# A change to a kernel

A Trainium2 kernel in Tile. Each change is traced through the code before it is run; then its result is given, and at the end why.

## The inputs

From the reference program:

~~~python
D_MODEL = 1024
BATCH = 1
SEQ = 512
DEPTH = 2
GRID_W = 64
CTX_LEN = 256
QBLK = 128
ROPE_THETA = 10000.0
NORM_EPS = 1e-6
N_BRANCH = 4
BRANCH_W = D_MODEL // 4
SGU_CHUNK = 128
SGU_GROUPS = 4
MLA_HEADS = 4
MLA_Q_RANK = D_MODEL // 4
MLA_KV_RANK = D_MODEL // 8
MLA_NOPE = 64
MLA_ROPE = 32
MLA_V = BRANCH_W // MLA_HEADS
CONV_W = 3
GQA_HEADS = 4
GQA_KV_HEADS = 2
GQA_HEAD_DIM = BRANCH_W // GQA_HEADS
N_GROUPS = 4
EXPERTS_PER_GROUP = 8
N_EXPERTS = N_GROUPS * EXPERTS_PER_GROUP
TOP_K = 2
D_EXPERT = D_MODEL // 4
MOE_BLK = 128
SPLIT_SIZES = (BRANCH_W, BRANCH_W,
               MLA_Q_RANK, MLA_KV_RANK, MLA_ROPE,
               BRANCH_W, BRANCH_W, BRANCH_W,
               GQA_HEADS * GQA_HEAD_DIM, GQA_KV_HEADS * GQA_HEAD_DIM, GQA_KV_HEADS * GQA_HEAD_DIM)
D_IN = sum(SPLIT_SIZES)
kernel_name = 'hybrid_gated_mixers_hmoe_dit'
_drawn_inputs = setup_inputs
def setup_inputs(seed: int = 0) -> dict:
    key = jax.random.key(seed)
    ks = iter(jax.random.split(key, 40))
    D = D_MODEL
    L = DEPTH
    def nrm(shape, scale):
        return jax.random.normal(next(ks), shape, jnp.float32) * scale
    def gain(shape):
        return 1.0 + nrm(shape, 0.02)
    return {
        'x': nrm((BATCH, SEQ, D), 1.0),
        'c': nrm((BATCH, D), 1.0),
        'ctx': nrm((BATCH, CTX_LEN, D), 1.0),
        'c_ctx': nrm((D,), 1.0),
        'w_ada': nrm((L, D, 6 * D), 0.5 * D ** -0.5),
        'b_ada': nrm((L, 6 * D), 0.02),
        'w_in': nrm((L, D, D_IN), D ** -0.5),
        'sgu_gain': gain((L, BRANCH_W)),
        'w_sgu': nrm((L, SGU_GROUPS, SGU_CHUNK, SGU_CHUNK), SGU_CHUNK ** -0.5),
        'b_sgu': gain((L, SGU_GROUPS, SGU_CHUNK)),
        'mla_q_gain': gain((L, MLA_Q_RANK)),
        'w_uq': nrm((L, MLA_Q_RANK, MLA_HEADS * (MLA_NOPE + MLA_ROPE)), MLA_Q_RANK ** -0.5),
        'mla_kv_gain': gain((L, MLA_KV_RANK)),
        'w_ukv': nrm((L, MLA_KV_RANK, MLA_HEADS * (MLA_NOPE + MLA_V)), MLA_KV_RANK ** -0.5),
        'w_conv': nrm((L, CONV_W, BRANCH_W), CONV_W ** -0.5),
        'gqa_q_gain': gain((L, GQA_HEAD_DIM)),
        'gqa_k_gain': gain((L, GQA_HEAD_DIM)),
        'w_gate': nrm((L, N_BRANCH, D, D), D ** -0.5),
        'b_gate': nrm((L, N_BRANCH, D), 0.02),
        'w_branch': nrm((L, N_BRANCH, BRANCH_W, D), BRANCH_W ** -0.5),
        'w_out': nrm((L, D, D), D ** -0.5),
        'w_group_router': nrm((L, D, N_GROUPS), D ** -0.5),
        'b_group_router': nrm((L, N_GROUPS), 0.01),
        'w_expert_router': nrm((L, D, N_EXPERTS), D ** -0.5),
        'b_expert_router': nrm((L, N_EXPERTS), 0.01),
        'w_expert_gate_up': nrm((L, N_EXPERTS, D, 2 * D_EXPERT), D ** -0.5),
        'w_expert_down': nrm((L, N_EXPERTS, D_EXPERT, D), D_EXPERT ** -0.5),
        'final_gain': gain((D,)),
    }
def setup_inputs(seed=0):
    import zlib
    import numpy as np
    out = dict(_drawn_inputs(seed))
    spreads = {}
    factors = {'ctx': 3.55,
     'sgu_gain': 8.0,
     'b_sgu': 7.095,
     'mla_q_gain': 8.0,
     'mla_kv_gain': 8.0,
     'gqa_q_gain': 8.0,
     'gqa_k_gain': 8.0,
     'b_gate': 8.0,
     'b_group_router': 5.569,
     'b_expert_router': 6.176,
     'final_gain': 3.12}
    for name, (base, spread) in spreads.items():
        noise = np.random.default_rng([zlib.crc32(name.encode()), seed]).standard_normal(out[name].shape)
        drawn = base * np.exp(spread * noise) if base else spread * noise
        out[name] = jnp.asarray(drawn.astype(out[name].dtype))
    for name, factor in factors.items():
        out[name] = (out[name] * factor).astype(out[name].dtype)
    return out
~~~

## The kernel

This version passes the check below. Parts that the changes do not touch are left out, as marked.

~~~python
import math
from contextlib import ExitStack
import concourse.bass as bass
import concourse.tile as tile
from concourse import mybir
from concourse._compat import with_exitstack
F32 = mybir.dt.float32
F32R = mybir.dt.float32r
F16 = mybir.dt.float16
I32 = mybir.dt.int32
U32 = mybir.dt.uint32
AF = mybir.ActivationFunctionType
# ... lines 13 to 15 left out
DRAM = bass.MemoryType.DRAM
D = 1024
P = 128
NCTX = 256
NLAT = 512
NTOK = 768
KT = D // P
EPS = 1e-6
NE = 32
# ... lines 25 to 27 left out
NSL = 64
FIRST = (0, 8, 16, 24, 1)
HEAVY = (12, 10)
RG = (4, 3)
RX = (4, 6)
@with_exitstack
def backbone(ctx: ExitStack, tc: tile.TileContext, x, c, ctx_in, c_ctx, w_ada, b_ada, w_in, sgu_gain, w_sgu,
# ... lines 35 to 38 left out
    in_order = set()
    class Engine:
        def __init__(self, e, name):
            self.e, self.name = e, name
        def __getattr__(self, op):
            f = getattr(self.e, op)
            def issue(*a, **k):
                ins = f(*a, **k)
# ... lines 47 to 50 left out
    V, S, T, G = (Engine(e, n) for e, n in ((nc.vector, "V"), (nc.scalar, "S"), (nc.tensor, "T"), (nc.gpsimd, "G")))
    dma = nc.sync.dma_start
    dmag = nc.gpsimd.dma_start
    def pool(name, side, bufs=1):
        return tc.tile_pool(name=name, bufs=bufs, side=side, reuse_waits="tile")
# ... lines 56 to 74 left out
    def faster(g, n):
        for j, _ in enumerate(g):
            if j % n == n - 1:
                yield
    def once(g):
        g()
        yield
    cst = ctx.enter_context(pool("cst", "left"))
    dram = ctx.enter_context(tc.tile_pool(name="dram", bufs=1, space=DRAM))
    def tap(name, ap):
        if dbg is not None and name in dbg:
# ... lines 86 to 95 stand in the diff
    V.memset(ones1, 1.0)
    onesm = cst.tile([P, 2, P], F32, name="onesm")
    V.memset(onesm[:, 0, :], 1.0 / 256)
    V.memset(onesm[:, 1, :], 1.0 / 128)
    epst = cst.tile([P, 1], F32, name="epst")
    V.memset(epst, EPS)
    trih = cst.tile([P, P], F16, name="trih")
    oneh = cst.tile([P, P], F16, name="oneh")
    V.memset(oneh, 1.0)
    ada_d = dram.tile([2, 2, 6 * D], F32, name="ada_d")
# ... lines 106 to 112 stand in the diff
    def split(hi, lo, src, scale=None, e=None):
        if scale is None:
            S.copy(hi, src)
            (e or V).tensor_tensor(out=lo, in0=src, in1=hi.bitcast(F32), op=ALU.subtract)
        else:
            S.mul(hi, src, scale)
            V.scalar_tensor_tensor(out=lo, in0=src, scalar=scale, in1=hi.bitcast(F32), op0=ALU.mult,
                                   op1=ALU.subtract)
    def mm3(o, l, r, first, last):
        T.matmul(o, l[1], r[0], start=first, stop=False)
        T.matmul(o, l[0], r[1], start=False, stop=False)
        T.matmul(o, l[0], r[0], start=False, stop=last)
    def rsqrt_steps(pl, src, n, scale, tag, rows=P, muls=()):
        r = pl.tile([P, rows], F32, tag=tag + "r", bufs=2 if rows < 8 else 1, name="rs_r")[:, 0:n]
        t = pl.tile([P, rows], F32, tag=tag + "t", bufs=2 if rows < 8 else 1, name="rs_t")[:, 0:n]
        S.activation(r, src, AF.Abs_reciprocal_sqrt, bias=epst, scale=float(scale))
        yield
        V.scalar_tensor_tensor(out=t, in0=src, scalar=EPS / scale, in1=r, op0=ALU.add, op1=ALU.mult)
        V.scalar_tensor_tensor(out=t, in0=t, scalar=-0.5 * scale, in1=r, op0=ALU.mult, op1=ALU.mult)
        for m in muls:
            V.tensor_tensor(out=m, in0=m, in1=r, op=ALU.mult)
        for m in muls or (r,):
            V.scalar_tensor_tensor(out=m, in0=t, scalar=1.5, in1=m, op0=ALU.add, op1=ALU.mult)
        yield r
# ... lines 137 to 148 left out
        S.activation(th, cr, AF.Tanh, scale=0.5)
        V.scalar_tensor_tensor(out=th, in0=th, scalar=1.0, in1=cr, op0=ALU.add, op1=ALU.mult)
        V.tensor_scalar(out=th, in0=th, scalar1=0.5, scalar2=None, op0=ALU.mult)
        pt = ps("ax")
# ... lines 153 to 171 left out
        pt = ps("ax")[:, 0:P]
# ... lines 173 to 180 left out
    def ada_group(l, g, pl, ps, tag, first=None):
# ... lines 182 to 193 left out
        V.tensor_tensor(out=a, in0=pa, in1=bt, op=ALU.add)
# ... lines 195 to 209 left out
    def norm_tile(pl, src, tag, jk):
        ss = pl.tile([P, 1], F32, tag=tag + "ss", bufs=2, name="ss")
        S.activation(jk, src, AF.Square, accum_out=ss)
        return rsqrt(pl, ss, 1, 1.0 / D, tag, 1)
    def norm_first(pl, ps, hnh, hnl, first):
        xT = pl.tile([P, KT, NTOK], F32, name="xT0")
# ... lines 216 to 221 left out
            xt = pl.tile([P, D], F32, tag="xn", bufs=2, name="xn")
# ... lines 223 to 229 left out
        for _ in range(5):
# ... lines 231 to 233 left out
        for _ in ag:
            pass
        for k in range(KT):
            for i, (c0, n) in ((1, CTXC), (0, LATC)):
                o, sc, sh = xT[:, k, c0:c0 + n], modT[0][:, i, 1, k:k + 1], modT[0][:, i, 0, k:k + 1]
                if k % 2:
                    S.activation(o, o, AF.Identity, bias=sh, scale=sc)
                else:
                    V.tensor_scalar(out=o, in0=o, scalar1=sc, scalar2=sh, op0=ALU.mult, op1=ALU.add)
            if k < 2:
                yield
            split(hnh[:, k, :], hnl[:, k, :], xT[:, k, :], e=G if k in (2, 5) else V)
        in_order.clear()
    def norm1(l, pl, ps, order, early, get, hnh, hnl):
        xn, hs_, rs = {}, {}, {}
        junk = pl.tile([P, D], F32, name="junk")
# ... lines 250 to 262 stand in the diff
            pt = ps()
            for a in range(2):
                for b in range(2):
                    k = 2 * k2 + a
                    T.transpose(pt[:, (2 * a + b) * P:(2 * a + b + 1) * P], xn[t + b][:, k * P:(k + 1) * P], ident)
            m = pl.tile([P, 2, 256], F32, tag="xm", bufs=3, name="xm")
            for a in range(2):
# ... lines 270 to 274 left out
                else:
                    S.activation(m[:, a, :], pt[:, 256 * a:256 * a + 256], AF.Identity, bias=sh, scale=sc)
            yield
            ks, cs = slice(2 * k2, 2 * k2 + 2), slice(t * P, t * P + 256)
            if k2 % 2:
                split(hnh[:, ks, cs], hnl[:, ks, cs], m)
            else:
                V.tensor_copy(hnh[:, ks, cs], m)
# ... lines 283 to 303 stand in the diff
                next(rs[t])
# ... lines 305 to 318 stand in the diff
    def mixer(l, sl, sr, get_hs, hs_done, first_raw=()):
        q0 = 0 if l == 0 else NCTX
        nq = NTOK - q0
        chq = [CTXC, LATC] if l == 0 else [LATC]
        cha = [CTXC, LATC]
        vt = vecT[l]
        hnp = ExitStack()
        hp = hnp.enter_context(pool(f"hn{l}", sl))
        hnh = hp.tile([P, KT, NTOK], F32R, name=f"hnh{l}")
        hnl = hp.tile([P, KT, NTOK], F32R, name=f"hnl{l}")
        ys, rings = ExitStack(), ExitStack()
        def open_right():
            yp = ys.enter_context(pool(f"y{l}", sr))
            yt = yp.tile([P, 2, 2, nq], F32, name=f"y_{l}")
# ... lines 333 to 336 left out
            w = rp.tile([P, 2048], F32, tag="raw", bufs=2, name="raw_in").rearrange("p (k f) -> p k f", k=KT)
            dma(w[:, :, 0:n], w_in[l, :, c0:c0 + n].rearrange("(k p) f -> p k f", p=P))
            return w
        def wtile(p_, m=P, bufs=2):
# ... lines 341 to 348 left out
        if l == 0:
            nf = norm_first(n1p, b, hnh, hnl, prepare(n1p, b))
# ... lines 351 to 393 left out
        order = [0, 256, 1184, 1440, 928, 1696, 512, 768, 1952]
        width = {768: 160}
        raws = dict(zip(order[2 * l:], first_raw))
# ... lines 397 to 440 left out
        ws = ap.tile([P, 4, P], F32, name="ws")
# ... lines 442 to 540 left out
        ws_ = [prep(job) for job in acj[:2 + 2 * l]]
# ... lines 542 to 571 left out
        def wk(n, tag, bufs=1, p_=tw):
            return p_.tile([P, 256 if tag == "mq0" else NLAT], F32, tag=tag, bufs=bufs, name=tag)[:, 0:n]
        def wpair(n, nm, p_=tp):
            return tuple(p_.tile([P, n], F32R, name=f"{nm}{x_}{l}") for x_ in "hl")
        def scaled(o, n, gain, tag, bufs):
            qg = wk(n, tag, bufs)
            S.activation(qg, o, AF.Copy, scale=gain)
            sq = wk(n, "sq", 2)
            S.activation(sq, o, AF.Square)
            return qg, sq
# ... lines 582 to 681 left out
        uqr = rp.tile([P, 2048], F32, tag="raw", bufs=2, name="raw_uq")
# ... lines 683 to 685 left out
        uqf = rp.tile([P, 2048], F32, tag="raw", bufs=2, name="uqf")[:, 0:1024]
# ... lines 687 to 699 left out
        for s_ in range(2):
# ... lines 701 to 766 left out
        pairs = [(lambda: gqa_pair(0), d_values, y32[3][:, 0, :]),
                 (lambda: gqa_pair(1), d_values, y32[3][:, 1, :]),
                 (lambda: mla_ready(0), b_values(0), y32[1][:, 0, :]),
                 (lambda: mla_ready(1), b_values(1), y32[1][:, 1, :])]
# ... lines 771 to 831 left out
        def units():
# ... lines 833 to 882 left out
        b = Banks(f"pg{l}", pj=3, pb=3, pa=1)
        gts, gw = ExitStack(), ExitStack()
        mp_ = gts.enter_context(pool(f"ms{l}", sr))
        npair = nq // 256
        mring = mp_.ring(npair * 8192)
        mf = [[mring.tile([P, 256], F32, name=f"mf{j}_{ft}_{l}") for ft in range(KT)] for j in range(npair)]
        ms = []
        mlo = [mp_.tile([P, KT, 256], F32R, tag=f"mlo{j}", bufs=1, name=f"mlo{j}_{l}") for j in range(npair)]
# ... lines 891 to 902 stand in the diff
        seq = [(bi, i, ft) for bi, i in enumerate((0, 2, 3, 1)) for ft in range(KT)]
        cur, ycs = {}, {}
        yr = {i: [y32[i][:, j, :] for j in range(2)] for i in (1, 3)}
        def gate_weights(n_):
            if n_ == len(seq):
                wr = gp.tile([P, 2048], F32, tag="raw", bufs=RG[l], name="raw_o").rearrange("p (k f) -> p k f", k=KT)
                dma(wr, w_out[l, :, 0:256].rearrange("(k p) f -> p k f", p=P))
                for k4 in range(2):
                    ks = slice(4 * k4, 4 * k4 + 4)
                    split(wA[0][:, ks, :], wA[1][:, ks, :], wr[:, ks, :])
# ... lines 913 to 917 left out
            if f == 0:
                wr = gp.tile([P, 2048], F32, tag="raw", bufs=RG[l], name="raw_g").rearrange("p (k f) -> p k f", k=KT)
                fs = slice(256 * f2, 256 * f2 + 256)
# ... lines 921 to 941 left out
        for n_, (bi, i, ft) in enumerate(seq):
# ... lines 943 to 980 left out
        for _ in ex:
# ... lines 982 to 989 left out
        for j in range(npair):
            raw_m.append(lambda: mring.tile([P, 2048], F32, name="raw_m"))
            raw_m.append(lambda j=j: mp_.tile([P, 2048], F32, tag=f"mlo{j}", bufs=1, name="raw_l"))
        raw_w = [lambda x_=x_: mp_.tile([P, 2048], F32, tag="woA" + x_, bufs=1, name="raw_a") for x_ in "hl"]
        return (ms, mlo, wA, y32, raw_m[:-2] + raw_w + raw_m[-2:]), done
    def post(l, sl, sr, mixed, ms_done, res_src):
        mh, ml, wA, y32, later = mixed
        t0 = 0 if l == 0 else 2
        nt = 6 - t0
        ntok = nt * P
        st = ExitStack()
        pp = st.enter_context(pool(f"post{l}", sl))
        hs = pp.tile([P, nt, D], F32, name=f"hs{l}")
        raws = {}
        rx = [pp.tile([P, 2048], F32, name=f"rx{j}_{l}") for j in range(RX[l])]
        lastp = ExitStack()
        slots_w = rx[3:] + rx[:3] + later + [lambda j=j: state["late"].tile([P, 2048], F32, name=f"late{j}_{l}")
                                             for j in range(4)]
        state = {}
        nh = HEAVY[l]
        units = [(p_,) for p_ in range(len(FIRST))]
        single = [(p_,) for p_ in range(len(FIRST), nh)]
        pairs = [(p_, p_ + 1) for p_ in range(nh, NE, 2)]
        a_ = 0
        for j, pr_ in enumerate(pairs):
            units.append(pr_)
            while a_ < len(single) and (a_ + 1) * len(pairs) <= (j + 1) * len(single):
                units.append(single[a_])
# ... lines 1018 to 1031 stand in the diff
            if callable(slots_w[s_]):
                slots_w[s_] = slots_w[s_]()
            r = slots_w[s_]
            raws[p_, i] = r.rearrange("p (k f) -> p k f", k=4 if i < 2 else 2)
            src = gu[512 * i:512 * i + 512, :] if i < 2 else dn
            dma(raws[p_, i], src.rearrange("(p k) f -> p k f", p=P))
        o, orr, rts = ExitStack(), ExitStack(), ExitStack()
        rr = rts.enter_context(pool(f"route{l}", sr))
        op = o.enter_context(pool(f"op{l}", sl))
        rp = orr.enter_context(pool(f"oring{l}", sr))
        b = Banks(f"po{l}", po=3, tr=2, r=1, rk=1, ix=1)
# ... lines 1043 to 1047 left out
        ws = [wA, wB, wA, wB]
# ... lines 1049 to 1053 left out
        yf = y32["t"].rearrange("p i j q -> p (i j q)")
# ... lines 1055 to 1080 left out
        def prefetch(n):
            for _ in range(n):
                if rest:
                    p_, i = rest.pop(0)
                    if p_ < len(FIRST):
                        load(p_, i, w_gu[l, FIRST[p_]], w_dn[l, FIRST[p_]])
                        continue
                    if p_ not in regs:
                        regs[p_] = nc.values_load(eid[0:1, p_:p_ + 1], engines=[mybir.EngineType.SP], min_val=0,
                                                  max_val=NE - 1)
                    load(p_, i, *(w[l, bass.ds(regs[p_], 1)].rearrange("o d f -> (o d) f") for w in (w_gu, w_dn)))
        prefetch(RX[l] - 3)
        lg = rr.tile([P, nt, 40], F32, name=f"lg{l}")
        V.memset(lg[:, :, 4:8], 0.0)
# ... lines 1095 to 1103 stand in the diff
        gm = rr.tile([P, nt], F32, name=f"gm{l}")
        half = nt // 2
        before = rr.tile([P, NE], F16, name=f"before{l}")
        V.memset(before, 0.0)
        Ms = []
        for a in range(2):
            Ms.append(rr.tile([P, half + 1, NE], F16, name=f"M{a}{l}"))
            V.memset(Ms[a][:, half, :], 0.0)
        pix = b("ix")[0:NE, 0:P]
        def first_hot(oh, mx, src, tag):
            sh = list(src.shape)
# ... lines 1115 to 1132 left out
        def route(a):
            ts = slice(a * half, (a + 1) * half)
# ... lines 1135 to 1151 left out
            second = first_hot(eh[:, 1], mx[:, 1], l2, "e")
# ... lines 1153 to 1158 left out
            for _ in second:
                yield
            V.tensor_tensor(out=oh4[:, 1], in0=ehg[1], in1=gb, op=ALU.mult)
            M = Ms[a]
            V.tensor_tensor(out=M[:, 0:half, :], in0=oh[:, 0], in1=oh[:, 1], op=ALU.add)
            yield
            pr = b("rk")[:, 0:(half + 1) * NE].rearrange("p (t e) -> p t e", e=NE)
            T.matmul(pr, oneh, before[:, None, :].to_broadcast([P, half + 1, NE]), start=True, stop=False)
            for t in range(half):
                T.matmul(pr[:, t + 1:half + 1, :], oneh, M[:, t:t + 1, :].to_broadcast([P, half - t, NE]), start=False,
                         stop=False)
# ... lines 1170 to 1176 stand in the diff
                V.tensor_tensor(out=t32[:, c_], in0=oh[:, c_], in1=pr[:, 0:half, :], op=ALU.mult)
            V.reduce_sum(rk[:, :, ts], t32, axis=AX.X)
            if a == 0:
                V.tensor_tensor(out=before, in0=M[:, 0, :], in1=M[:, 1, :], op=ALU.add)
                for t in range(2, half):
                    V.tensor_tensor(out=before, in0=before, in1=M[:, t, :], op=ALU.add)
            yield
            R_ = rr.tile([P, 2, half, P], F16, tag="R", bufs=1, name="R_")
            for c_ in range(2):
                V.tensor_tensor(out=R_[:, c_], in0=iot[:, None, :].to_broadcast([P, half, P]),
                                in1=rk[:, c_, ts, None].to_broadcast([P, half, P]), op=ALU.is_equal)
# ... lines 1188 to 1193 left out
            kr, kd, ec = (rr.tile([NE, n], F32, name=f"k{x_}{l}") for x_, n in (("r", NE), ("d", NE), ("c", 4)))
            V.tensor_tensor(out=kr, in0=pr[0:NE, half, :], in1=keyb, op=ALU.add)
            V.tensor_tensor(out=kd, in0=kr, in1=ident[0:NE, 0:NE], op=ALU.mult)
            V.reduce_sum(ec[:, 0:1], kd, axis=AX.X)
            V.tensor_scalar(out=kd, in0=kr, scalar1=ec[:, 0:1], scalar2=None, op0=ALU.is_gt)
            V.reduce_sum(rank, kd, axis=AX.X)
            V.tensor_scalar(out=perm, in0=iot[0:NE, 0:NE], scalar1=rank, scalar2=None, op0=ALU.is_equal)
            ps = rr.tile([NE, P], F32, name=f"pixs{l}")
# ... lines 1202 to 1213 stand in the diff
            cn = rr.tile([1, 4], F32, name=f"cn{l}")
            V.reduce_max(cn[:, 0:1], pe[:, NE:NE + nh], axis=AX.X)
            V.reduce_max(cn[:, 1:2], pe[:, NE + nh:2 * NE], axis=AX.X)
            V.tensor_scalar(out=cn[:, 0:1], in0=cn[:, 0:1], scalar1=-float(P), scalar2=0.0, op0=ALU.add, op1=ALU.max)
            V.tensor_scalar(out=cn[:, 1:2], in0=cn[:, 1:2], scalar1=-float(NSL), scalar2=0.0, op0=ALU.add, op1=ALU.max)
            V.tensor_tensor(out=cn[:, 2:3], in0=cn[:, 0:1], in1=cn[:, 1:2], op=ALU.add)
            V.tensor_copy(cni, cn[:, 2:3])
        def placed(pt, ps):
            T.matmul(pt[:, 0:nh], ps, perm[:, 0:nh], start=True, stop=True)
# ... lines 1223 to 1232 left out
        def choice_weights():
            vc = rr.tile([P, 2, nt], F32, name=f"vc{l}")
            l8 = rr.tile([P, nt, 8], F32, name=f"l8{l}")
            for a in range(2):
                ts = slice(a * half, (a + 1) * half)
# ... lines 1238 to 1245 left out
            pg = softmax_exp(lg[:, :, 0:4], gm, 4, f"gs{l}")
# ... lines 1247 to 1259 left out
        def router_sets():
# ... lines 1261 to 1269 left out
            for i in sets:
# ... lines 1271 to 1275 left out
                ts = tmp[:, 640:676]
# ... lines 1277 to 1281 left out
                ws = rp.tile([P, KT, 36], F32, name=f"wrs{i}_{l}")
# ... lines 1283 to 1298 left out
        def norm2(t, i):
# ... lines 1300 to 1315 left out
            for a in range(2):
                fs = slice(512 * a, 512 * a + 512)
# ... lines 1318 to 1321 left out
        order = [(qr, t) for qr in range(2) for t in range(nt)] + [(2, 0)]
# ... lines 1323 to 1325 left out
        early = {}
        def product(qr, t, ks):
            if 0 in ks:
                early[qr, t] = b("po")[:, 0:256]
            for k in ks:
                ts = slice(t % 2 * P, t % 2 * P + P)
# ... lines 1332 to 1335 left out
        for qr, t in order:
# ... lines 1337 to 1339 left out
            fs = slice(256 * qr, 256 * qr + 256)
# ... lines 1341 to 1362 left out
        state["late"] = lastp.enter_context(pool(f"late{l}", sl))
        wv = state["wv"] = state["late"].tile([P, 2, nt, NE], F32, name=f"wv{l}")
        in_order.add("V")
        for _ in route(1):
            pass
        in_order.clear()
        prefetch(len(slots_w) - len(thirds) + len(rest))
# ... lines 1370 to 1381 stand in the diff
        return R_
    def slots(pl, rk, vt_, wv, nt, b):
        pi, pw = b("ax")[:, 0:NE], b("h")[:, 0:NE]
        for c_ in range(2):
            for t in range(nt):
# ... lines 1387 to 1403 stand in the diff
        mp = mo.enter_context(pool(f"moe{l}", sr))
        b = Banks(f"pm{l}", tr=2, gu=2, h=1, y=1, ax=1)
        xgs = [yf[:, j * D:(j + 1) * D] for j in range(yf.shape[1] // D)]
        while len(xgs) < 3:
            xgs.append(mp.tile([P, D], F32, name=f"xg{len(xgs)}_{l}"))
            G.memset(xgs[-1], 0.0)
        def col(v, u):
            return v[:, column(u):column(u) + 1]
        def gather(xg, ig):
            G.indirect_dma_start(out=xg, out_offset=None, in_=hn_d[l],
                                 in_offset=bass.IndirectOffsetOnAxis(ap=ig, axis=0),
                                 bounds_check=ntok - 1, oob_is_err=False)
        def sides(u):
            return [(u[0], slice(0, P))] if len(u) == 1 else [(p_, slice(64 * h, 64 * h + 64)) for h, p_ in enumerate(u)]
        def transposed(xg):
            xT = mp.tile([P, KT, P], F32, tag="xT", bufs=2, name="xT")
# ... lines 1420 to 1426 left out
        def up(pg, xT, u, i):
            for k in range(4):
                for p_, rs_ in sides(u):
                    T.matmul(pg[rs_, :], xT[:, 4 * i + k, rs_], raws[p_, i][:, k, :], start=(i + k == 0),
                             stop=(i == 1 and k == 3))
        def hidden(pg):
            h = mp.tile([P, DE], F32, tag="h", bufs=2, name="h")
            S.activation(h, pg[:, 0:DE], AF.Tanh, scale=0.5)
            V.scalar_tensor_tensor(out=h, in0=h, scalar=1.0, in1=pg[:, 0:DE], op0=ALU.add, op1=ALU.mult)
            V.tensor_tensor(out=h, in0=pg[:, DE:2 * DE], in1=h, op=ALU.mult)
            return h
        def hidden_t(h):
            pt = b("h")[:, 0:DE]
            hk = h.rearrange("s (p k) -> s k p", k=2)
            for k in range(2):
                T.transpose(pt[:, k * P:(k + 1) * P], hk[:, k, :], ident)
            hT = mp.tile([P, 2, P], F32, tag="hT", bufs=2, name="hT")
            S.mul(hT, pt.rearrange("p (k q) -> p k q", k=2), 0.5)
            return hT
        def down(py, hT, u):
            for k in range(2):
                for a in range(2):
# ... lines 1449 to 1476 stand in the diff
            V.tensor_scalar(out=cap, in0=rank.to_broadcast([NE, P]), scalar1=nh - 0.5, scalar2=float(P - NSL),
                            op0=ALU.is_lt, op1=ALU.mult)
            V.tensor_scalar(out=cap, in0=cap, scalar1=float(NSL), scalar2=None, op0=ALU.add)
            pc = b("ax")[:, 0:NE]
            T.matmul(pc, cap, ident[0:NE, 0:NE], start=True, stop=True)
            ct = mp.tile([P, nt, NE], F32, name="ct")
            for c_ in range(2):
                V.scalar_tensor_tensor(out=ct, in0=vv[:, c_], scalar=0.0,
                                       in1=pc[:, None, :].to_broadcast([P, nt, NE]), op0=ALU.is_gt, op1=ALU.mult)
# ... lines 1486 to 1494 stand in the diff
                             w_dn[l, bass.ds(e, 1)].rearrange("o d f -> (o d) f"))
                    gather(xgs[0], igo)
                    xT = transposed(xgs[0])
                    pg = b("gu")
                    for i in range(2):
                        up(pg, xT, (0,), i)
# ... lines 1501 to 1509 stand in the diff
            pw = b("ax")[0:NE, 0:P]
            for c_ in range(2):
                for t in range(nt):
                    T.matmul(pw, wv[:, c_, t, :], hits(mp, rk, c_, t, "Rw", F32), start=(c_ == 0 and t == 0),
                             stop=(c_ == 1 and t == nt - 1))
            pws = mp.tile([NE, P], F32, name=f"pws{l}")
            S.copy(pws, pw)
# ... lines 1517 to 1522 stand in the diff
                extra["fg"] = rx[1][:, 0:D]
                dma(extra["fg"], bcast(final_gain, 0, D))
                return
            for i in range(2):
                extra["g1"].append(rx[0][:, i * D:(i + 1) * D])
                dma(extra["g1"][i], bcast(ada_d[0, i], 5 * D, D))
            extra["raw"] = [r.rearrange("p (k f) -> p k f", k=KT) for r in rx[1:3]]
            for i in range(2):
                dma(extra["raw"][i], w_in[1, :, 256 * i:256 * i + 256].rearrange("(k p) f -> p k f", p=P))
        def consumed(n):
            prefetch(n)
            before, used["n"] = used["n"], used["n"] + n
# ... lines 1535 to 1548 stand in the diff
                hT = hidden_t(h_prev)
# ... lines 1550 to 1588 stand in the diff
    if stop == "mix0":
        ms_done()
        return
    hs, w, st0, ro = post(0, "left", "right", ms, ms_done, first)
    extra = moe(0, "right", hs, ro, 6)
# ... lines 1594 to 1605 stand in the diff
        cb.close()
# ... lines 1607 to 1647 stand in the diff
    m[:, 256:384] = i[:, None] % 32 == i[None, :] % 32
# ... lines 1649 to 1654 stand in the diff
    m[:, 656:688], m[0:NE, 688], m[0:NE, 689] = key[None, :], key, np.arange(NE)
    def table(rot):
        nf = rot // 4
        fr = np.float32(10000.0) ** (-np.arange(nf, dtype=np.float32) / np.float32(nf))
        t = np.arange(NLAT)
        row, col = (t // 64).astype(np.float32), (t % 64).astype(np.float32)
        a = np.concatenate([row[:, None] * fr, col[:, None] * fr], -1)
        a = np.concatenate([np.zeros((NCTX, rot // 2), np.float32), a], 0)
        return np.cos(a).T.astype(np.float32), np.sin(a).T.astype(np.float32)
    r = np.ones((P, 4, NTOK), np.float32)
# ... lines 1665 to 1675 left out
def kernel(**inputs):
# ... lines 1677 to 1685 left out
    for name, a in given.items():
        a = _np.ascontiguousarray(a)
        arrays[f"in_{name}_dram"] = a
        args.append(nc.dram_tensor(f"in_{name}_dram", a.shape, _mybir.dt.from_np(a.dtype), kind="ExternalInput").ap())
    for i, (shape, dtype) in enumerate(_OUTS):
        dt = _mybir.dt.from_np(_np.dtype(dtype))
        args.append(nc.dram_tensor(f"out_{i}_dram", shape, dt, kind="ExternalOutput").ap())
# ... lines 1693 to 1697 left out
~~~

## The check

Each version is built for the chip and then run in the instruction-level simulator with its race detector on. The run must end, and the outputs must be finite and agree with the reference within bounds. A version can fail by a data race, a semaphore race, a deadlock, NaN or inf, wrong values, a read of memory that it has not written, or a refusal by the build. The simulator fills memory that was never written with NaN and refuses most reads of bytes that still belong to an earlier tile. Tile gives a tile its slot at its first write; tiles of one tag take their slots in the order in which the code first writes them, while other ready work may be reordered; a deadlock over slots is found when the kernel is built.

## Change 1, to the kernel above

~~~diff
--- before.py
+++ after.py
@@ -86,10 +86,10 @@
             dmag(dbg[name], ap)
     def bcast(src, off, n, parts=P):
         return bass.AP(tensor=src.tensor, offset=src.offset + off, ap=[[0, parts], [1, n]])
-    mats = cst.tile([P, 5 * P + 56], F32, name="mats")
+    mats = cst.tile([P, 5 * P + 60], F32, name="mats")
     ident, tri = mats[:, 0:128], mats[:, 128:256]
     dup, bd, iot = mats[:, 256:384], mats[:, 384:512], mats[:, 512:640]
-    tokid = mats[:, 640:646]
+    tokid = [[mats[:, 640:646], mats[:, 690:696]], [mats[:, 640:646], mats[:, 696:700]]]
     iot8m = mats[:, 648:656]
     keyb, keyc, eidc = mats[0:NE, 656:688], mats[0:NE, 688:689], mats[0:NE, 689:690]
     ones1 = cst.tile([P, P], F32, name="ones1")
@@ -106,7 +106,7 @@
     hs_d = dram.tile([NTOK, D], F32, name="hs_d")
     hn_d = [dram.tile([(NTOK, NLAT)[l], D], F32, name=f"hn_d{l}") for l in range(2)]
     yac_d = [dram.tile([2, P, 2, (NTOK, NLAT)[l]], F32, name=f"yac_d{l}") for l in range(2)]
-    y_d = [dram.tile([(NTOK, NLAT)[l], D], F32, name=f"y_d{l}") for l in range(2)]
+    y_d = [dram.tile([2 * (NTOK, NLAT)[l], D], F32, name=f"y_d{l}") for l in range(2)]
     sT = cst.tile([P, KT, 32], F32, name="sT")
     vecT = [cst.tile([P, 64], F32, name=f"vecT{l}") for l in range(2)]
     modT = [cst.tile([P, 2, 2, KT], F32, name=f"modT{l}") for l in range(2)]
@@ -250,13 +250,14 @@
         S.activation(junk[:, 0:1], epst, AF.Abs_reciprocal_sqrt)
         def summed(t):
             if t not in hs_:
-                hs_[t] = get(t)
+                hs_[t] = get(t, ps)
             ss = pl.tile([P, 1], F32, tag="n1ss", bufs=3, name="ss")
             S.activation(junk, hs_[t], AF.Square, accum_out=ss)
             rs[t] = rsqrt_steps(pl, ss, 1, 1.0 / D, "n1", 1)
         def scaled(t):
             r = next(rs[t])
-            xn[t] = pl.tile([P, D], F32, tag="xn", bufs=3, name="xn")
+            late_ = t in order[4:]
+            xn[t] = pl.tile([P, D], F32, tag="xc" if late_ else "xn", bufs=2 if late_ else 3, name="xn")
             V.tensor_scalar(out=xn[t], in0=hs_[t], scalar1=r, scalar2=None, op0=ALU.mult)
         def turned(t, k2):
             i = 1 if t < 2 else 0
@@ -283,21 +284,19 @@
                 V.tensor_tensor(out=hnl[:, ks, cs], in0=m, in1=hnh[:, ks, cs].bitcast(F32), op=ALU.subtract)
         in_order.update("VS")
         a, b_, c_, d_ = order[:4]
-        for t in order[:4]:
+        for t in (a, b_):
             early(t)
-        for t in order[4:]:
-            early(t)
-            hs_[t] = get(t, pl.tile([P, D], F32, name=f"hc{t}"), G)
-        for t in (a, b_):
             summed(t)
             next(rs[t])
         scaled(a)
         scaled(b_)
         ta, tb = ([turned(t, k2) for k2 in range(KT // 2)] for t in (a, c_))
-        for e in "A0 A1 A0 A2 A1 s2 A3 A2 r2 s3 A3 r3 x2 x3 B0 B1 B0 B2 B1 B3 B2 B3".split():
+        for e in "A0 e2 A1 A0 A2 A1 s2 A3 A2 r2 e3 A3 s3 r3 x2 x3 B0 B1 B0 B2 B1 B3 B2 B3".split():
             k, t = int(e[1]), order[int(e[1])]
             if e[0] in "AB":
                 next((ta if e[0] == "A" else tb)[k], None)
+            elif e[0] == "e":
+                early(t)
             elif e[0] == "s":
                 summed(t)
             elif e[0] == "r":
@@ -305,14 +304,13 @@
             else:
                 scaled(t)
         for t in order[4:]:
+            early(t)
             summed(t)
         for t in order[4:]:
             next(rs[t])
+            scaled(t)
         in_order.clear()
         yield
-        for t in order[4:]:
-            scaled(t)
-            yield
         for k2 in range(KT // 2):
             yield from turned(order[4], k2)
             yield
@@ -891,12 +889,6 @@
         wA = tuple(mp_.tile([P, KT, 256], F32R, tag="woA" + x_, bufs=1, name=f"woA{x_}{l}") for x_ in "hl")
         gp = gw.enter_context(pool(f"g{l}", sl))
         def extras():
-            if l == 0:
-                zero = gp.tile([P, 2048], F32, tag="raw", bufs=RG[l], name="zero")
-                G.memset(zero, 0.0)
-                for j in range(NTOK // 256):
-                    dma(y_d[0][256 * j:256 * j + 256, :].rearrange("(p a) f -> p (a f)", a=2), zero)
-                yield
             for a in ([(0, 1), (0, 2), (1, 0), (1, 1), (1, 2)] if l == 0 else []):
                 yield from ada_group(*a, gp, b, "raw")
         ex = extras()
@@ -1018,14 +1010,13 @@
                 a_ += 1
         units += single[a_:]
         nu = len(units)
-        nt_ = nu + len(pairs)
         def column(u):
             return u[0] if len(u) == 1 else nh + (u[0] - nh) // 2
         thirds = []
         for n_, u in enumerate(units):
-            thirds += [(p_, i) for i in range(2) for p_ in u]
-            if n_:
-                thirds += [(p_, 2) for p_ in units[n_ - 1]]
+            own = [(p_, 1) for p_ in u]
+            before_ = [(p_, 2) for p_ in units[n_ - 1]] if n_ else []
+            thirds += [(p_, 0) for p_ in u] + (before_ + own if n_ == nu - 1 else own + before_)
         thirds += [(p_, 2) for p_ in units[-1]]
         def load(p_, i, gu, dn):
             s_ = thirds.index((p_, i)) % len(slots_w)
@@ -1095,9 +1086,11 @@
         ss = rp.tile([P, nt, 4], F32, name=f"ss2{l}")
         w = pp.tile([P, 2, nt], F32, name=f"w_{l}")
         rk = pp.tile([P, 2, nt], F32, name=f"rk{l}")
-        vv = pp.tile([P, 2, nt, NE], F16, name=f"vv{l}")
+        vvs = pp.tile([P, nt * NE], F32, name=f"vv{l}")
+        vv = vvs.bitcast(F16).rearrange("p (c t e) -> p c t e", c=2, e=NE)
         cni = pp.tile([1, 1], I32, name=f"cni{l}")
-        ix = pp.tile([P, nt_], I32, name=f"ix{l}")
+        ix = pp.tile([P, nu], I32, name=f"ix{l}")
+        ig = pp.tile([P, nu], I32, name=f"ig{l}")
         ws_ = pp.tile([P, nu], F32, name=f"ws{l}")
         perm = pp.tile([NE, NE], F32, name=f"perm{l}")
         rank = pp.tile([NE, 1], F32, name=f"rank{l}")
@@ -1170,7 +1163,7 @@
             T.matmul(pr, trih, M, start=False, stop=True)
             for c_ in range(2):
                 V.tensor_tensor(out=vv[:, c_, ts], in0=oh[:, c_],
-                                in1=tokid[:, ts, None].to_broadcast([P, half, NE]), op=ALU.mult)
+                                in1=tokid[l][c_][:, ts, None].to_broadcast([P, half, NE]), op=ALU.mult)
             yield
             t32 = rr.tile([P, 2, half, NE], F32, tag="t32", bufs=1, name="t32")
             for c_ in range(2):
@@ -1202,12 +1195,9 @@
             V.tensor_copy(ps, pix)
             pt = b("tr")
             placed(pt, ps)
-            T.matmul(pt[:, nu:nt_], ps, perm[:, nh + 1::2], start=True, stop=True)
             pe = b("r")[0:1, 0:2 * NE]
             T.matmul(pe[:, 0:NE], eidc, perm, start=True, stop=True)
-            f = rr.tile([P, nt_], F32, name="idx_f")
-            V.tensor_scalar(out=f, in0=pt[:, 0:nt_], scalar1=0.0, scalar2=8192.0, op0=ALU.is_equal, op1=ALU.mult)
-            V.scalar_tensor_tensor(out=ix, in0=pt[:, 0:nt_], scalar=-1.0, in1=f, op0=ALU.add, op1=ALU.add)
+            indices(rr, pt[:, 0:nu], ntok, ig, ix)
             V.tensor_copy(eid, pe[:, 0:NE])
             V.tensor_tensor(out=ec[:, 1:2], in0=ec[:, 0:1], in1=keyc, op=ALU.subtract)
             T.matmul(pe[:, NE:2 * NE], ec[:, 1:2], perm, start=True, stop=True)
@@ -1370,12 +1360,19 @@
         choice_weights()
         rts.close()
         b.close()
-        return hs, w, st, (pp, raws, load, prefetch, rx, yf, ms_done, rk, vv, ix, cni, ws_, wv, lastp, units, column,
-                           placed, rank, nh)
+        return hs, w, st, (pp, raws, load, prefetch, rx, slots_w, yf, ms_done, rk, vv, vvs, ix, ig, cni, ws_, wv, lastp, units,
+                           column, placed, rank, nh)
     def spread(wv, vv, w, nt):
         for c_ in range(2):
             V.scalar_tensor_tensor(out=wv[:, c_], in0=vv[:, c_], scalar=0.0,
                                    in1=w[:, c_, :, None].to_broadcast([P, nt, NE]), op0=ALU.is_gt, op1=ALU.mult)
+    def indices(pl, v, ntok, ig, ix):
+        f = [pl.tile([P, v.shape[-1]], F32, tag=f"idx{j}", bufs=1, name="idx_f") for j in range(2)]
+        V.tensor_scalar(out=f[0], in0=v, scalar1=0.0, scalar2=8192.0, op0=ALU.is_equal, op1=ALU.mult)
+        V.scalar_tensor_tensor(out=f[0], in0=v, scalar=-1.0, in1=f[0], op0=ALU.add, op1=ALU.add)
+        V.tensor_scalar(out=f[1], in0=v, scalar1=float(ntok), scalar2=-float(ntok), op0=ALU.is_gt, op1=ALU.mult)
+        V.tensor_tensor(out=ig, in0=f[0], in1=f[1], op=ALU.add)
+        V.tensor_copy(ix, f[0])
     def hits(pl, rk, c_, t, tag, dt):
         R_ = pl.tile([P, P], dt, tag=tag, bufs=2, name="R_")
         V.tensor_scalar(out=R_, in0=iot, scalar1=rk[:, c_, t:t + 1], scalar2=None, op0=ALU.is_equal)
@@ -1387,17 +1384,14 @@
                 z = dict(start=(c_ == 0 and t == 0), stop=(c_ == 1 and t == nt - 1))
                 T.matmul(pi, hits(pl, rk, c_, t, "Ri", F16), vt_[:, c_, t, :], **z)
                 T.matmul(pw, hits(pl, rk, c_, t, "Rw", F32), wv[:, c_, t, :], **z)
-        f = pl.tile([P, NE], F32, tag="sf", bufs=1, name="idx_f")
-        V.tensor_scalar(out=f, in0=pi, scalar1=0.0, scalar2=8192.0, op0=ALU.is_equal, op1=ALU.mult)
-        V.scalar_tensor_tensor(out=f, in0=pi, scalar=-1.0, in1=f, op0=ALU.add, op1=ALU.add)
-        ix = pl.tile([P, NE], I32, tag="si", bufs=1, name="idx_i")
-        V.tensor_copy(ix, f)
+        ig, ix = (pl.tile([P, NE], I32, tag=f"si{j}", bufs=1, name="idx_i") for j in range(2))
+        indices(pl, pi, nt * P, ig, ix)
         ws = pl.tile([P, NE], F32, tag="sw", bufs=1, name="wso")
         S.copy(ws, pw)
-        return ix, ws
-    def moe(l, sr, hs, st, nt):
-        (pp, raws, load, prefetch, rx, yf, mixer_done, rk, vv, ix, cni, ws_, wv, lastp, units, column, placed, rank,
-         nh) = st
+        return ig, ix, ws
+    def moe(l, sr, hs, st, nt, final=None):
+        (pp, raws, load, prefetch, rx, slots_w, yf, mixer_done, rk, vv, vvs, ix, ig, cni, ws_, wv, lastp, units, column,
+         placed, rank, nh) = st
         ntok = nt * P
         nu = len(units)
         mo = ExitStack()
@@ -1449,28 +1443,30 @@
                     for p_, rs_ in sides(u):
                         T.matmul(py[rs_, 512 * a:512 * a + 512], hT[:, k, rs_], raws[p_, 2][:, k, 512 * a:512 * a + 512],
                                  start=k == 0, stop=k == 1)
-        def scatter(py, u, iss, w_):
+        written = []
+        def scatter(py, is_, w_):
             yo = mp.tile([P, D], F32, tag="yo", bufs=3, name="yo")
-            if l:
+            if py is None:
+                G.memset(yo, 0.0)
+            elif l:
                 V.scalar_tensor_tensor(out=yo, in0=py, scalar=w_, in1=extra["g1"][0], op0=ALU.mult, op1=ALU.mult)
             else:
                 S.activation(yo[:, 0:512], py[:, 0:512], AF.Copy, scale=w_)
                 V.tensor_scalar(out=yo[:, 512:1024], in0=py[:, 512:1024], scalar1=w_, scalar2=None, op0=ALU.mult)
-            for (_, rs_), is_ in zip(sides(u), iss):
-                G.indirect_dma_start(out=y_d[l], out_offset=bass.IndirectOffsetOnAxis(ap=is_, axis=0), in_=yo[rs_],
-                                     in_offset=None, bounds_check=ntok - 1, oob_is_err=False, compute_op=ALU.add)
+            ins = G.indirect_dma_start(out=y_d[l], out_offset=bass.IndirectOffsetOnAxis(ap=is_, axis=0), in_=yo,
+                                       in_offset=None, bounds_check=2 * ntok - 1, oob_is_err=False)
+            for o in written:
+                tc.declare_no_dep(ins.ins, o.ins, reason="a token's choice is in one slot")
+            written.append(ins)
         extra = {"g1": []}
         if l:
             extra["g1"].append(mp.tile([P, D], F32, name="g1"))
             dma(extra["g1"][0], bcast(ada_d[l, 0], 5 * D, D))
         for n_ in range(3):
-            gather(xgs[n_], col(ix, units[n_]))
-        if l:
-            for t in range(nt):
-                dma(y_d[1][t * P:(t + 1) * P, :], hs[:, t, :])
+            gather(xgs[n_], col(ig, units[n_]))
         more = nc.values_load(cni[0:1, 0:1], min_val=0, max_val=2 * ntok)
         rko = pp.tile([P, 2, nt], F32, name=f"rko{l}")
-        igo = pp.tile([P, 1], I32, name=f"igo{l}")
+        igo, iso = (pp.tile([P, 1], I32, name=f"{n_}{l}") for n_ in ("igo", "iso"))
         wgo = pp.tile([P, 1], F32, name=f"wgo{l}")
         with tc.If(more > 0):
             cap = mp.tile([NE, P], F32, name="cap")
@@ -1486,9 +1482,10 @@
                 V.reduce_sum(rko[:, c_, :], ct, axis=AX.X)
                 V.tensor_tensor(out=rko[:, c_, :], in0=rk[:, c_, :], in1=rko[:, c_, :], op=ALU.subtract)
             with tc.For_i(0, -(-(ntok - NSL) // P), 1):
-                ixo, wso = slots(mp, rko, vv, wv, nt, b)
+                ino, ixo, wso = slots(mp, rko, vv, wv, nt, b)
                 with tc.For_i(0, NE, 1) as e:
-                    V.tensor_copy(igo, ixo[:, bass.ds(e, 1)])
+                    V.tensor_copy(igo, ino[:, bass.ds(e, 1)])
+                    V.tensor_copy(iso, ixo[:, bass.ds(e, 1)])
                     V.tensor_copy(wgo, wso[:, bass.ds(e, 1)])
                     for i in range(3):
                         load(0, i, w_gu[l, bass.ds(e, 1)].rearrange("o d f -> (o d) f"),
@@ -1501,9 +1498,10 @@
                     hT = hidden_t(hidden(pg))
                     py = b("y", D)
                     down(py, hT, (0,))
-                    scatter(py, (0,), (igo,), wgo)
+                    scatter(py, iso, wgo)
+                    written.clear()
                 V.tensor_scalar(out=rko, in0=rko, scalar1=-float(P), scalar2=None, op0=ALU.add)
-            gather(xgs[0], col(ix, units[0]))
+            gather(xgs[0], col(ig, units[0]))
             for i in range(3):
                 load(0, i, w_gu[l, FIRST[0]], w_dn[l, FIRST[0]])
         def place_weights():
@@ -1517,6 +1515,21 @@
             pt = b("ax")
             placed(pt, pws)
             S.copy(ws_, pt[:, 0:nu])
+        tiles = (0, 1, 2, 3) if l else (2, 3, 4, 5, 0, 1)
+        nearby = 4 if l else 2
+        def y_load(t, yt):
+            dma(yt.rearrange("p (c f) -> p c f", c=2),
+                y_d[l].rearrange("(c r) f -> r c f", c=2)[t * P:(t + 1) * P])
+            return yt
+        def z(t, yt, part=None):
+            y0, y1 = yt[:, 0:D], yt[:, D:2 * D]
+            if part != 1:
+                V.tensor_tensor(out=y0, in0=y0, in1=y1, op=ALU.add)
+            if part == 0:
+                return
+            if l == 0:
+                V.tensor_tensor(out=y0, in0=y0, in1=extra["g1"][1 if t < 2 else 0], op=ALU.mult)
+            V.tensor_tensor(out=hs[:, t, :], in0=hs[:, t, :], in1=y0, op=ALU.add)
         used = {"n": 0}
         def later_loads():
             if l:
@@ -1535,14 +1548,13 @@
             if before < 3 * NE - 10 <= used["n"]:
                 later_loads()
         xT = transposed(xgs[0])
-        gather(xgs[0], col(ix, units[3]))
+        gather(xgs[0], col(ig, units[3]))
+        scatter(None, col(ix, units[-1]), None)
         h_prev = None
-        for n_ in range(nu + 1):
-            u = units[n_] if n_ < nu else None
-            if u:
-                pg = b("gu")
-                up(pg, xT, u, 0)
-                consumed(len(u))
+        for n_, u in enumerate(units):
+            pg = b("gu")
+            up(pg, xT, u, 0)
+            consumed(len(u))
             if n_ == 0:
                 place_weights()
             if h_prev is not None:
@@ -1550,39 +1562,71 @@
             if n_ + 1 < nu:
                 xT_n = transposed(xgs[(n_ + 1) % 3])
                 if n_ + 4 < nu:
-                    gather(xgs[(n_ + 4) % 3], col(ix, units[n_ + 4]))
-            if u:
+                    gather(xgs[(n_ + 4) % 3], col(ig, units[n_ + 4]))
+            def second():
                 up(pg, xT, u, 1)
                 consumed(len(u))
-                h_new = hidden(pg)
-            if h_prev is not None:
-                v = units[n_ - 1]
-                py = b("y", D)
-                down(py, hT, v)
-                consumed(len(v))
-                second = nu + column(v) - nh
-                scatter(py, v, (col(ix, v),) if len(v) == 1 else (col(ix, v)[0:NSL], ix[0:NSL, second:second + 1]),
-                        col(ws_, v))
+                return hidden(pg)
+            def before():
+                if h_prev is not None:
+                    v = units[n_ - 1]
+                    py = b("y", D)
+                    down(py, hT, v)
+                    consumed(len(v))
+                    scatter(py, col(ix, v), col(ws_, v))
+            if n_ < nu - 1:
+                h_new = second()
+                before()
+            else:
+                before()
+                h_new = second()
             h_prev = h_new
             xT = xT_n
+        in_order.update("VS")
+        yt = {}
+        free = [s_ for s_ in slots_w if all(s_ is not r for r in rx)]
+        for t in tiles[:nearby]:
+            yt[t] = y_load(t, free.pop(0))
+        hT = hidden_t(h_prev)
+        u = units[-1]
+        py = b("y", D)
+        down(py, hT, u)
+        ro = pp.tile([P, nt], F32, name=f"ro{l}")
+        for t in range(nt):
+            V.tensor_scalar(out=ro[:, t:t + 1], in0=col(ig, u), scalar1=-float(P * t), scalar2=None, op0=ALU.add)
+        z(tiles[0], yt[tiles[0]], 0)
+        ends = [rx[3][:, j * D:(j + 1) * D] for j in range(2)]
+        for a in range(2):
+            fs = slice(512 * a, 512 * a + 512)
+            V.tensor_tensor(out=ends[0][:, fs], in0=py[:, fs], in1=extra["g1"][0][:, fs], op=ALU.mult)
+            if l == 0:
+                S.copy(ends[1][:, fs], py[:, fs])
+        z(tiles[0], yt[tiles[0]], 1)
+        def plus(t, ps):
+            e = 1 if l == 0 and t < 2 else 0
+            if l == 0 and t == 0:
+                V.tensor_tensor(out=ends[1], in0=ends[1], in1=extra["g1"][1], op=ALU.mult)
+            sel = vvs[:, 0:P]
+            V.tensor_scalar(out=sel, in0=iot, scalar1=ro[:, t:t + 1], scalar2=col(ws_, u), op0=ALU.is_equal, op1=ALU.mult)
+            pt = []
+            for a in range(2):
+                pt.append(ps())
+                T.matmul(pt[a], sel, ends[e][:, 512 * a:512 * a + 512], start=True, stop=True)
+            for a in range(2):
+                fs = slice(512 * a, 512 * a + 512)
+                V.tensor_tensor(out=hs[:, t, fs], in0=hs[:, t, fs], in1=pt[a], op=ALU.add)
+        if l == 0:
+            z(tiles[1], yt[tiles[1]])
+            in_order.clear()
+        else:
+            final(tiles, lambda: b("gu"), lambda t: t == tiles[0] or z(t, yt[t]), plus, hs, extra["fg"], yt)
+            in_order.clear()
         mo.close()
         lastp.close()
         mixer_done()
         b.close()
+        extra.update(y_load=y_load, z=z, plus=plus)
         return extra
-    def combine(hs, cp, g1, order):
-        yl = {}
-        for t in order:
-            yl[t] = cp.tile([P, D], F32, tag="y", bufs=6, name="y")
-            dma(yl[t], y_d[0][t * P:(t + 1) * P, :])
-        def early(t):
-            e = V if t == order[0] else G
-            e.tensor_tensor(out=yl[t], in0=yl[t], in1=g1[1 if t < 2 else 0], op=ALU.mult)
-        def get(t, h=None, e=V):
-            h = hs[:, t, :] if h is None else h
-            e.tensor_tensor(out=h, in0=hs[:, t, :], in1=yl[t], op=ALU.add)
-            return h
-        return early, get
     def first(t):
         return ctx_in[0, t * P:(t + 1) * P, :] if t < 2 else x[0, (t - 2) * P:(t - 1) * P, :]
     ms, ms_done = mixer(0, "left", "right", None, lambda: None)
@@ -1594,12 +1638,15 @@
     cb = ExitStack()
     cp0 = cb.enter_context(pool("cb0", "left"))
     def hidden_state():
-        early, get0 = combine(hs, cp0, extra["g1"], (2, 3, 4, 5, 0, 1))
-        def get(t, h=None, e=V):
-            h = get0(t, h, e)
+        yt = {t: extra["y_load"](t, cp0.tile([P, 2048], F32, tag="y", bufs=4, name="y")) for t in (4, 5, 0, 1)}
+        def early(t):
+            if t in yt:
+                extra["z"](t, yt[t])
+        def get(t, ps):
+            extra["plus"](t, ps)
             if t >= 2:
-                dma(hs_d[t * P:(t + 1) * P, :], h)
-            return h
+                dma(hs_d[t * P:(t + 1) * P, :], hs[:, t, :])
+            return hs[:, t, :]
         return early, get
     def left_done():
         tap("hs0", hs)
@@ -1607,41 +1654,38 @@
         st0.close()
     ms, ms_done = mixer(1, "right", "left", hidden_state, left_done, extra["raw"])
     hs1, w, st1, ro = post(1, "right", "left", ms, ms_done, lambda t: hs_d[t * P:(t + 1) * P, :])
-    extra = moe(1, "left", hs1, ro, 4)
-    with pool("cb1", "right") as cp:
-        fg = extra["fg"]
-        yl = {}
-        for t in range(4):
-            yl[t] = cp.tile([P, D], F32, name=f"yl{t}")
-            dma(yl[t], y_d[1][t * P:(t + 1) * P, :])
-        ss = cp.tile([P, 4], F32, name="ssf")
-        S.activation(ss[:, 0:1], epst, AF.Abs_reciprocal_sqrt, bias=epst)
-        def finish(t):
-            h, o = yl[t], cp.tile([P, D], F32, name=f"o{t}")
-            S.activation(o, h, AF.Square, accum_out=ss[:, t:t + 1])
-            st = rsqrt_steps(cp, ss[:, t:t + 1], 1, 1.0 / D, "nf", 1)
-            next(st)
-            yield
-            r = next(st)
-            for a in range(1 + t // 3):
-                n = D // (1 + t // 3)
-                fs = slice(a * n, (a + 1) * n)
-                V.scalar_tensor_tensor(out=o[:, fs], in0=h[:, fs], scalar=r, in1=fg[:, fs], op0=ALU.mult, op1=ALU.mult)
-                dma(out[0, t * P:(t + 1) * P, fs], o[:, fs])
-        in_order.update("VSG")
-        before = None
-        for t in range(4):
-            f = finish(t)
-            next(f)
-            if before is not None:
-                next(before, None)
-            before = f
-        next(before, None)
-        in_order.clear()
+    def final(tiles, ps, early, plus, h, fg, yt):
+        with pool("cb1", "right") as cp:
+            ss = cp.tile([P, 4], F32, name="ssf")
+            S.activation(ss[:, 0:1], epst, AF.Abs_reciprocal_sqrt, bias=epst)
+            def finish(t):
+                early(t)
+                plus(t, ps)
+                o = yt[t][:, D:2 * D]
+                S.activation(o, h[:, t, :], AF.Square, accum_out=ss[:, t:t + 1])
+                st = rsqrt_steps(cp, ss[:, t:t + 1], 1, 1.0 / D, "nf", 1)
+                next(st)
+                yield
+                r = next(st)
+                for a in range(1 + t // 3):
+                    n = D // (1 + t // 3)
+                    fs = slice(a * n, (a + 1) * n)
+                    V.scalar_tensor_tensor(out=o[:, fs], in0=h[:, t, fs], scalar=r, in1=fg[:, fs], op0=ALU.mult,
+                                           op1=ALU.mult)
+                    dma(out[0, t * P:(t + 1) * P, fs], o[:, fs])
+            before = None
+            for t in tiles:
+                f = finish(t)
+                next(f)
+                if before is not None:
+                    next(before, None)
+                before = f
+            next(before, None)
+    moe(1, "left", hs1, ro, 4, final)
     st1.close()
 def _constants():
     import numpy as np
-    m = np.zeros((P, 5 * P + 56), np.float32)
+    m = np.zeros((P, 5 * P + 60), np.float32)
     i = np.arange(P)
     m[:, 0:128] = np.eye(P)
     m[:, 128:256] = i[:, None] < i[None, :]
@@ -1649,6 +1693,7 @@
     m[:, 384:512] = (i[:, None] // 64 == i[None, :] // 64) / 64.0
     m[:, 512:640] = i[None, :]
     m[:, 640:646] = i[:, None] + 128 * np.arange(6)[None, :] + 1
+    m[:, 690:696], m[:, 696:700] = m[:, 640:646] + NTOK, m[:, 640:644] + NLAT
     m[:, 648:656] = np.arange(8)[None, :] - 8
     key = -np.arange(NE) / 64.0
     key[list(FIRST)] += 4096.0 * np.arange(len(FIRST), 0, -1)
~~~

### Trace

**Step 1. Hunks in order.**
- `mats` grows by 4 columns. `tokid` becomes a table `[l][c_]` with columns 690:696 and 696:700.
- `y_d[l]` gets `2 * (NTOK, NLAT)[l]` rows.
- `norm1`: `get(t, ps)`, tag `xc` for the late tiles, event string with `e2`, `e3`; the `hc` tiles go.
- `extras`: zeroing of `y_d[0]` goes.
- `thirds`: order of the last unit changes; `nt_` goes.
- `vvs` fp32 tile under `vv`; new `ig`; `ix` shrinks to `nu`.
- `indices` replaces two index blocks; `slots` returns three tiles.
- `scatter`: plain write, whole `yo`, `declare_no_dep`; seeding of `y_d[1]` goes.
- Overflow loop: `ino`, `iso`. Tail: `y_load`, `z`, `plus`, `ends` in `rx[3]`, `sel` in `vvs`.
- `hidden_state` uses 4 tiles of 2048. `final` moves inside `moe`. `_constants` fills the columns.

**Step 2. Are the identities exact and the columns free?** `keyb` is 656:688, `keyc` 688, `eidc` 689, so 690:700 is unused, and the width is 700. `m[:, 640:646] + NTOK` gives 769..1536; `m[:, 640:644] + NLAT` gives 513..1024. fp16 holds integers to 2048 exactly, so `vv` is exact. For l=1 `ts` ends at 4, inside both slices.

**Step 3. `indices` by hand, ntok=768.** v=0: f0 = -1+8192 = 8191, f1 = 0, both indices are out of bounds and skipped. v=768: `is_gt` 768 is false, ig = ix = 767. v=769: f0 = 768, f1 = -768, ig = 0, ix = 768. v=1536: ig 767, ix 1535, equal to `bounds_check=2 * ntok - 1`. Each VectorE instruction takes at most one tensor from PSUM, `v`, as the Trainium skill's PSUM page demands. The call in `route` precedes the text of `indices`, but `post` runs only after that definition.

**Step 4. Is every row of `y_d` written once before its read?** Zeroing and seeding are gone, so unwritten rows would be NaN. A token's first choice is row r and its second r+ntok, so the union of slots covers all 2*ntok rows. Units 0..nu-2 are scattered in `before()`. For the last unit `scatter(None, col(ix, units[-1]), None)` writes zeros. Choices over capacity go through `scatter(py, iso, wgo)`. A token that picks both experts of a pair now has two distinct rows, so one DMA of 128 rows names no row twice, which the DMA page requires. Coverage closes; ordering is next.

**Step 5. Order of the scatters.** `declare_no_dep` removes edges between scatters in `written`; their rows are disjoint by step 4, except skipped ones. Overflow scatters come before the list is used: `written.clear()` empties it, so main scatters keep their edges to them. `y_load` reads `y_d[l]` with no declaration against any scatter. Whether the builder keeps all unordered writers for that read, and how the detector treats the declared pairs, is left open here.

**Step 6. Weight slots.** For l=0: nh=12, singles 5..11, ten pairs; at j=9, 7*10 <= 10*7, so the last unit is (11,), nu=22. For l=1 five singles, eleven pairs; the last is (9,), nu=21. Consumption: first trip takes (0,0),(0,1); a middle trip takes own 0, own 1, then the earlier 2; the last trip takes own 0, earlier 2, own 1. `thirds` builds that order. 95 of 96 are counted by `consumed`, crossing 86 once.

**Step 7. Can `y_load` overwrite the last weights?** It precedes `down(py, hT, u)`. Printed entries of `later` are 6+2 for l=0 and 4+2 for l=1; the start of `raw_m` is left out. With none added, 4+8+4 and 6+6+4 both give 16 slots. Third 95 sits in slot 15; `free` starts at slot 4 (two taken) or 6 (four taken). No overlap. `rx[3]` is slot 0, whose last third is 80; `rx[0:3]` end by 85, below the 86 of `later_loads`. The constant agrees with 16.

**Step 8. Last unit through `plus`.** `sel[s, q]` is w where q = ig - 128t; 8191-128t never falls in 0..127. The matmul gives [token, 512], one bank per `ps()`. Stale rows of `xg` meet weight zero; could they be NaN there? The same rows already pass `transposed` and any of the `xgs` not taken from `yf` is memset, while gathers overwrite only whole rows; `yf` is the mixer's `y32["t"]`, whose writers are partly left out. Gating: l=0 uses `ends[0]` times g1[0]; `ends[1]` is multiplied at t==0, before t=1 in the order (2,3,4,5,0,1) that `tiles` gives. For l=1 `scatter` has already applied g1, and `z` adds to `hs`, replacing the removed seed.

**Step 9. `vvs` reuse.** nt*NE fp32 is 192 or 128 words, equal in bytes to 2*nt*NE fp16, and `sel` needs 128. `slots` and `ct` read `vv` earlier in program order; the tile's tracked history orders `sel` after them, and each `sel` after the previous matmul.

**Step 10. Lifetimes.** For l=0, `ro`, `ws_`, `vvs`, `rx`, `hs` are in `pp`, closed only by `st0.close()` in `left_done`; `plus` needs nothing from `mp`. In `norm1` the late `scaled` now runs before the first `yield`, so dropping `hc` leaves no later read of `hs` except tracked DMAs. For l=1 `final` runs before `mo.close()`, and `b("gu")` is still open. `cb1` opens above `late1` on the right and closes first.

**Step 11. Slots and space.** `xc` has two buffers for two tiles. `plus` takes two banks, and its V adds depend on the matmuls and on work traced earlier, so no cycle forms. `o` overwrites y1 after `z` has read it. `cb0` grows from 24 to 32 KiB, while `hc` (8 KiB) is swapped for `xc` (8 KiB); the total cannot be formed from the printed lines.

**Step 12. Weighing.** No certain fault was met. The riskiest new access is the `y_load` read of rows no longer zeroed; it is closed by the zero scatter for `units[-1]` together with the two-row scheme of `tokid`. What remains is the declared independence of the scatters, which might show as a data race, and the 8 KiB in `cb0`. The forecast is that the version passes.

Verdict before the run: it passes the check (chance of passing: 71 in 100).

### Result

The version passed the check. It also gave the right result on a Trainium2 chip.

## Why change 1 passed

A near version produced NaN or inf:

~~~text
NonfiniteError: y_d0_77 has 6144 nan elements, 2.34375%
~~~

From that version to this one:

~~~diff
--- before.py
+++ after.py
@@ -1447,5 +1447,7 @@
         def scatter(py, is_, w_):
             yo = mp.tile([P, D], F32, tag="yo", bufs=3, name="yo")
-            if l:
+            if py is None:
+                G.memset(yo, 0.0)
+            elif l:
                 V.scalar_tensor_tensor(out=yo, in0=py, scalar=w_, in1=extra["g1"][0], op0=ALU.mult, op1=ALU.mult)
             else:
@@ -1548,6 +1550,6 @@
         xT = transposed(xgs[0])
         gather(xgs[0], col(ig, units[3]))
+        scatter(None, col(ix, units[-1]), None)
         h_prev = None
-        end = {}
         for n_, u in enumerate(units):
             pg = b("gu")
~~~

The easiest break is coverage of `y_d`. The zero fill of `y_d[0]` and the seeding of `y_d[1]` are gone, and the loop's `before()` scatters only `units[n_ - 1]`, so the last unit's product never reaches DRAM: it enters through `plus`. Yet `y_load` reads both rows of every token. The line that keeps this right is `scatter(None, col(ix, units[-1]), None)`, with `G.memset(yo, 0.0)` filling `yo`. It writes zeros to exactly the rows the last unit owns, so `z` adds nothing for those choices and `plus` supplies the product once.

The near version lacks those lines. Its message, 6144 NaN elements at 2.34375%, fits a read of 262144 elements: 128 tokens by two rows of 1024. The NaNs equal six rows, likely six choices of unit (11,) in one token tile. The message names only `y_d0_77`, not the reading instruction.

The deciding rule is the checker's, stated with the task: memory never written holds NaN. The code settles which rows are written. The declared independence of the scatters stands because `tokid` gives each choice its own row.

The trace in hindsight. Step 4 decided it: two rows per token, units 0 to nu-2 scattered in `before()`, and the last unit's rows written as zeros; step 12 named that same access. The counts hold: 22 and 21 units, 95 of 96 thirds consumed and, by the printed entries alone, 16 slots with third 95 in slot 15.

The pass settles step 5's doubt about the declared pairs as far as the race detector goes, and step 11's uncounted 8 KiB in `cb0`; the right result on the chip speaks for that run. Step 7 rested on the left-out start of `raw_m`, and step 8 on partly left-out writers of `yf`.

To carry over. When a change removes the zero fill or seed of a DRAM buffer and relies on scatters to cover it, list every row read and find its writer, especially for a last unit whose result takes another path.
